# A change to a kernel

A Trainium2 kernel in raw Bass. Each change is traced through the code before it is run; then its result is given, and at the end why.

## The inputs

From the reference program:

~~~python
D_MODEL = 2048
BATCH = 1
SEQ = 256
DEPTH = 1
DEC_BATCH = 8
DEC_SEQ = 4
PAST_LEN = 256
PAGE_SIZE = 128
GDN_HEADS = 8
GDN_DK = 128
GDN_DV = 128
GDN_CONV = 4
GDN_CHUNK = 64
GDN_QK_W = GDN_HEADS * GDN_DK
GDN_V_W = GDN_HEADS * GDN_DV
DSA_HEADS = 8
DSA_KV_HEADS = 2
DSA_HEAD_DIM = 128
IDX_HEADS = 8
IDX_DIM = 64
IDX_SCALE = IDX_HEADS ** -0.5 * IDX_DIM ** -0.5
DSA_TOPK = 256
Q_BLOCK = 128
ROPE_THETA = 500000.0
ROPE_FRACTION = 4
D_FF = 5632
FFN_CONV = 3
NORM_EPS = 1e-6
kernel_name = "hybrid_gdn_dsa_convffn_decode_step"
~~~

The reference program's inputs, by name, type and shape:

~~~text
x_prompt: float32 [1, 256, 2048]
x_sample: float32 [8, 4, 2048]
c_prompt: float32 [1, 2048]
c_sample: float32 [8, 2048]
cache_k: float32 [1, 20, 128, 2, 128]
cache_v: float32 [1, 20, 128, 2, 128]
cache_idx_k: float32 [1, 20, 128, 64]
page_table: int32 [8, 2]
state_gdn: float32 [1, 8, 8, 128, 128]
state_gdn_conv: float32 [1, 8, 3, 3072]
state_ffn_conv: float32 [1, 8, 2, 11264]
w_ada: float32 [1, 2048, 12288]
b_ada: float32 [1, 12288]
g_norm1: float32 [1, 2048]
w_in: float32 [1, 2048, 10328]
w_gdn_conv: float32 [1, 4, 3072]
a_log: float32 [1, 8]
dt_bias: float32 [1, 8]
g_gdn_norm: float32 [1, 128]
w_gdn_out: float32 [1, 1024, 2048]
w_dsa_out: float32 [1, 1024, 2048]
w_o: float32 [1, 2048, 2048]
g_norm2: float32 [1, 2048]
w_up: float32 [1, 2048, 11264]
w_ffn_conv: float32 [1, 3, 11264]
b_ffn_conv: float32 [1, 11264]
w_down: float32 [1, 5632, 2048]
g_final: float32 [2048]
~~~

## The kernel

This version passes the check below. Parts that the changes do not touch are left out, as marked.

~~~python
from contextlib import ExitStack
import numpy as np
import concourse.bass as bass
from concourse import mybir
P = 128
D_MODEL, SEQ, DB, TS = 2048, 256, 8, 4
PAGE, PAST, NPOOL = 128, 256, 20
H, DK, CONV = 8, 128, 4
QH, KV, HD = 8, 2, 128
IH, ID = 8, 64
D_FF, FCONV = 5632, 3
ROPE_THETA, EPS = 500000.0, 1e-6
NS = DB * TS
N = SEQ + NS
NC = 1 + DB
NCP = NC + NC % 2
# ... lines 17 to 21 left out
QKV_T, Z_T, DSA_T = 3 * H, H, 16
# ... lines 23 to 26 left out
LV = 7
L_S = PAST + TS
TOPK_P, TOPK_S = min(256, SEQ // 4), min(256, L_S // 4)
IDX_SCALE = IH ** -0.5 * ID ** -0.5
NEG_MASK, NEG_TAKEN, BIG = -2.0e38, -3.0e38, 1.0e30
# ... lines 32 to 42 left out
PHASES = [("ada1", 2 * KT // CT * (KT // KS)), ("small", KT // KS), ("dsa", DSA_T // CT * (KT // KS)), ("z", Z_T // CT * (KT // KS)),
# ... lines 44 to 58 left out
UNITS = KV + QH
# ... lines 60 to 64 left out
def in_slot(j):
    n, s = divmod(j, KT // KS)
    if N_DSA <= n < N_Z:
        return BASE["dsa"] + D_ORDER[n - N_DSA] * (KT // KS) + s
# ... lines 69 to 78 left out
TB = 4
# ... lines 80 to 82 left out
TURN_COL = 4 * P - CT * TB * NCP
# ... lines 84 to 94 left out
    total, at, gaps = sum(w[k] for k in FILL), 0, [[] for _ in range(NPOS)]
# ... lines 96 to 104 left out
def mix_slot(j):
    kind, i = KIND[j]
    if kind == "A":
        return BASE["ada2"] + TB * (KT // KS) * (i // KT) + i % KT // KS
# ... lines 109 to 133 left out
def constants():
    f = np.float32
    c = {}
    c["ident"] = np.eye(P, dtype=f)
    c["ones"] = np.ones((P, P), f)
    j, i = np.meshgrid(np.arange(P), np.arange(P), indexing="ij")
    c["neg"] = np.where(i >= j, 0.0, -BIG).astype(f)
    c["lev"] = np.stack([((i >> (l + 1)) == (j >> (l + 1))) & (((i >> l) & 1) == 1) & (((j >> l) & 1) == 0)
                         for l in range(LV)], 1).astype(f)
    hj, js, hi_, is_ = j // NS, j % NS, i // NS, i % NS
    same = (hj == hi_) & (js % DB == is_ % DB)
    tj, ti = js // DB, is_ // DB
# ... lines 146 to 154 stand in the diff
    rot_m = np.zeros((P, 2, P), f)
    for n, d in enumerate((HD, ID)):
        rot = d // 4
        half = rot // 2
        inv = (f(ROPE_THETA) ** (-np.arange(half, dtype=f) * f(2.0 / rot))).astype(f)
        ang = (pos[None, :] * inv[:, None]).astype(f)
        cos, sin = np.cos(ang).astype(f), np.sin(ang).astype(f)
# ... lines 162 to 164 left out
            tab[o:o + half, 2 * n + 1] = tab[o + half:o + rot, 2 * n + 1] = sin
            for a in range(half):
                rot_m[o + half + a, n, o + a] = -1.0
                rot_m[o + a, n, o + half + a] = 1.0
    c["rope"], c["rotm"] = tab, rot_m
# ... lines 170 to 189 stand in the diff
DEAD = ("rope", "rotm", "causal", "causal_s")
def decoder_step(nc, A, O):
    f32, f32r, i32 = mybir.dt.float32, mybir.dt.float32r, mybir.dt.int32
    ALU, ACT, AX = mybir.AluOpType, mybir.ActivationFunctionType, mybir.AxisListType
    ds = bass.ds
    ctx = ExitStack()
    with ctx:
        base0 = ((nc.sbuf_base + 31) // 32) * 32
        class Place:
            def __init__(self, at):
                self.at = at
            def take(self, name, shape, dt=f32):
                size = 4 * int(np.prod(shape[1:]))
                t = nc.alloc_sbuf_tensor_at(name, shape, dt, offset=self.at)
                self.at += (size + 31) // 32 * 32
                return t
        fixed = Place(base0)
        consts_at = fixed.at
        consts = fixed.take("consts", [P, sum(CONST_SIZE.values())])
        cv, off = {}, 0
        for name, size in CONST_SIZE.items():
            if name == DEAD[0]:
                dead_at = (consts_at + 4 * off + 31) // 32 * 32
                dead_end = consts_at + 4 * (off + sum(CONST_SIZE[d] for d in DEAD))
            cv[name] = consts[:, off:off + size]
            off += size
# ... lines 216 to 222 stand in the diff
        causal_s, sel, eps_c, one_c = cv["causal_s"], cv["sel"], cv["eps"], cv["one"]
        vec = fixed.take("vec", [P, V_ALL])
        ada = fixed.take("ada", [P, 6 * KT, NC])
        c_f = fixed.take("c_f", [P, KT, NCP])
        ptab = fixed.take("ptab", [1, DB * (PAST // PAGE)], i32)
# ... lines 228 to 262 left out
        dsa = pl.take("dsa", [P, DSA_T, N])
        small_at = pl.at
        ikk = pl.take("ikk", [P, N])
        sm_iw = pl.take("sm_iw", [H, N])
# ... lines 267 to 269 left out
        ip = Place(in_at)
        ccx = ip.take("ccx", [P, QKV_T, NS])
        ctmp = ip.take("ctmp", [P, QKV_T, DB])
        wk_s = Place(ip.at).take("wk_s", [P, L_S])
        wsel = Place(ip.at + 4 * 272).take("wsel", [P, 2, P])
        ctl = ip.take("ctl", [P, QKV_T, HI_S])
        cpt = ip.take("cpt", [P, QKV_T, CONV - 1])
        ik_c = Place(ip.at).take("ik_c", [P, DB // 2, L_S])
        cy = ip.take("cy", [P, 2, CT, N])
        rt = ip.take("rt", [P, CT, N])
        bias_p = ip.take("bias_p", [P, P + SEQ])
        bias_s = ip.take("bias_s", [P, L_S])
        s_p = ip.take("s_p", [P, P + SEQ])
        s_s = ip.take("s_s", [P, L_S])
        p_t = ip.take("p_t", [P, 3, P])
        stat = ip.take("stat", [P, 4, 3])
        vtok = ip.take("vtok", [P, 2, KV * HD])
        vtok_s = ip.take("vtok_s", [P, KV * HD])
        pn = ip.take("pn", [P, NS])
        pn_t = ip.take("pn_t", [P, P])
        o_n = ip.take("o_n", [P, 2, P])
# ... lines 291 to 307 stand in the diff
        sm_b = zp.take("sm_b", [H, N])
        sm_t = zp.take("sm_t", [H, 2, N])
        rel = zp.take("rel", [P, 4, SEQ])
# ... lines 311 to 317 stand in the diff
        hs = Place(ht_at).take("hs", [P, KT, NS])
        np_.at += 4 * HB * N
        hf = np_.take("hf", [P, HB, SEQ])
        amul = np_.take("amul", [P, KT, NC])
        gp = Place(ring_at + 2 * 4 * KS * CT * P)
# ... lines 323 to 331 left out
        sqs = sq_.take("sqs", [P, 2 * H, NS])
# ... lines 333 to 335 left out
        rows_q = Place(gq.at).take("rows_q", [H, 4, H, NS])
# ... lines 337 to 387 left out
        hcx = fh.take("hcx", [P, 2 * FT, NS])
        htmp = Place(ht_at).take("htmp", [P, 2 * FT, DB])
        for q_ in (pl, gq, tp, fh):
            assert q_.at <= nc.sbuf_usable_end, (q_.at, nc.sbuf_usable_end)
        bank = [ctx.enter_context(nc.psum_tensor(f"bank{i}", [P, 512], f32)) for i in range(8)]
# ... lines 393 to 415 left out
        G = {n: sem("gdn_" + n) for n in (
            "pe rq tr sq ssq ln rowm e dec kend nv t bt xs us s1c r1 o rs on ot og oh ol spout").split()}
        Q = {n: sem("quad_" + n) for n in "pe kqv e dec nv t bt xs ksc r us o rs on up og oh ol".split()}
        sin, sout = [sem("quad_sin0"), sem("quad_sin1")], [sem("quad_sout0"), sem("quad_sout1")]
        g_steps = ["bc", "kt", "vt"] + [f"{n}{l}" for l in range(LV) for n in ("x", "dt")] + ["u0", "s1", "ks", "u1", "s2"]
# ... lines 421 to 424 left out
        X = {n: sem("dsa_" + n) for n in (
            "load raw rot rotd v l8 iwt iwd sw idx rel acc iqm sidx srel ssc newk ikl kvl vt vtd clr qm "
# ... lines 427 to 490 left out
        def _(sp):
# ... lines 492 to 498 left out
            def load_four(r, use, at, k):
                sp.wait_ge(raw_free[r], use + 1)
                sp.dma_start(raw_m[r], A["stream"][ds(at, TB, step=KT // KS), :, k * CT * P:(k + 1) * CT * P].rearrange("s p n -> p s n")).then_inc(raw_in[r], 16)
# ... lines 502 to 509 left out
            def gather_kv(k):
# ... lines 511 to 513 left out
                sp.dma_start(v_c[:, b, g, :],
                              A["cv"][ds(pid, 1), :, :].rearrange("s p n -> (s p) n")).then_inc(X["kvl"], 16)
# ... lines 516 to 597 left out
        def _(act):
# ... lines 599 to 773 left out
            for n in range(1, N_IN + 1):
# ... lines 775 to 779 left out
                elif n - 1 < N_QKV or n == N_IN:
                    if n - 1 == N_Z:
                        act.wait_ge(X["acc"], 2 * IH)
# ... lines 783 to 789 left out
                if n == 2:
                    act.wait_ge(X["iwt"], 1)
                    A_(iw_t[:, :, :].rearrange("p c n -> p (c n)"), bank[6][:, 0:2 * IH], ACT.Copy, scale=IDX_SCALE)
                    A_(iwc[:, :], bank[6][:, 2 * IH:2 * IH + 2], ACT.Copy, scale=IDX_SCALE).then_inc(X["iwd"], 1)
                if n == 3:
                    rows_b()
                if n == 4:
                    act.wait_ge(X["rotd"], 3)
                    for s_ in range(2):
                        act.dma_start(iq_sw[ID * s_:ID * (s_ + 1), :, :],
                                      dsa[ID * (1 - s_):ID * (2 - s_), 12:12 + IH // 2, SEQ:]).then_inc(X["sw"], 16)
                    act.dma_start(O["ik"], ikk[0:ID, :]).then_inc(out_done, 16)
                if n == 5:
# ... lines 803 to 805 left out
                    A_(vtok_s[0:NS, :], bank[5][0:NS, 0:KV * HD], ACT.Copy).then_inc(X["vtd"], 1)
                    act.wait_ge(X["rotd"], 4)
                    act.dma_start(O["k"], dsa[:, QH:QH + KV, :].rearrange("p k n -> p (k n)")).then_inc(out_done, 16)
                    act.dma_start(O["v"], dsa[:, QH + KV:QH + 2 * KV, :].rearrange("p k n -> p (k n)")).then_inc(out_done, 16)
# ... lines 810 to 823 left out
                if n == 7:
                    for s_ in range(2):
                        act.wait_ge(X["sidx"], s_ + 1)
                        A_(rel_s[:, s_, :], bank[6 + s_][:, 0:L_S], ACT.Relu).then_inc(X["srel"], 1)
# ... lines 828 to 858 left out
            def pair_act(u, k):
# ... lines 860 to 862 left out
                if k in range(2, 2 + 2 * LV, 2):
                    l = (k - 2) // 2
                    act.wait_ge(G["pe"], g_pe(u, f"x{l}"))
                    if l == 0:
                        act.wait_ge(G["bt"], LV * u + 2)
# ... lines 868 to 1041 left out
        def _(dve):
            V = nc.vector
            T_, S_, STT, CP = V.tensor_tensor, V.tensor_scalar, V.scalar_tensor_tensor, V.tensor_copy
            row = lambda a: a.rearrange("p k n -> p (k n)")
            def cond_copy(n):
# ... lines 1047 to 1049 left out
                CP(cond_2[n % 2][:, :], bank[2 * (n % 2)][:, 0:CT * P]).then_inc(cond_cp, 1)
# ... lines 1051 to 1066 left out
            def scale_x(q):
                xq = x[:, 4 * q:4 * q + 4, :]
                T_(xq, xq, bank[7][:, 0:N].unsqueeze(1).to_broadcast([P, 4, N]), ALU.mult).then_inc(xr_ready, 1)
# ... lines 1070 to 1117 left out
            of_b16 = lambda a: a.unsqueeze(2).to_broadcast([P, KT, TS, DB])
            def second_scale():
                STT(amul[:, :, :], ada[:, 4 * KT:5 * KT, :], 1.0, vec[:, V_G2:V_G2 + KT].unsqueeze(2).to_broadcast([P, KT, NC]), ALU.add, ALU.mult)
                dve.drain()
            def second_samples(ks, count):
                T_(hs_p[:, ks, :], hs[:, ks, :], bank[7][:, SEQ:N].unsqueeze(1).to_broadcast([P, count, NS]), ALU.mult)
                dve.drain()
                sh = ada[:, 3 * KT + ks.start:3 * KT + ks.stop, 1:NC].unsqueeze(2).to_broadcast([P, count, TS, DB])
# ... lines 1126 to 1133 left out
            def second_norm():
                ka, kb = slice(0, 4), slice(4, KT)
# ... lines 1136 to 1152 left out
            bc4 = lambda a, s: a.to_broadcast(s)
            def cos_part(n):
# ... lines 1155 to 1160 left out
                if n == 0:
                    CP(sm_a[:, :], bank[1][0:H, 0:N])
                    CP(sm_b[:, :], bank[1][32:32 + H, 0:N])
                    CP(sm_iw[:, :], bank[1][64:64 + H, 0:N])
# ... lines 1165 to 1177 left out
            def rows_part():
                dve.wait_ge(row_act, 1)
                STT(sm_t[:, 1, :], sm_t[:, 0, :], 0.0, sm_a[:, :], ALU.max, ALU.add)
                S_(sm_b[:, :], sm_b[:, :], 1.0, None, ALU.add)
                dve.drain()
                V.memset(sm_t[:, 0, :], 1.0)
                S_(sm_t[:, 1, :], sm_t[:, 1, :], heads_v[:, 0:1], -1.0, ALU.mult, ALU.mult)
                V.reciprocal(rows[:, 1, :], sm_b[:, :])
                dve.drain()
                for c in range(2):
                    V.tensor_tensor_scan(rows[:, 0, c * P:(c + 1) * P], sm_t[:, 0, 0:P], sm_t[:, 1, c * P:(c + 1) * P], 0.0,
                                         ALU.mult, ALU.add)
                CP(rows[:, 0, SEQ:SEQ + DB], sm_t[:, 1, SEQ:SEQ + DB])
                for t in range(1, TS):
# ... lines 1192 to 1195 left out
                for c in range(2):
                    S_(rows[:, 3, c * P:(c + 1) * P], rows[:, 0, c * P:(c + 1) * P], rows[:, 0, (c + 1) * P - 1:(c + 1) * P], None, ALU.subtract)
                T_(rows[:, 3, SEQ:].rearrange("p (t b) -> p t b", b=DB), rows[:, 0, SEQ:].rearrange("p (t b) -> p t b", b=DB),
                   rows[:, 0, N - DB:N].unsqueeze(1).to_broadcast([H, TS, DB]), ALU.subtract).then_inc(row_dve, 1)
            def accumulate(m):
                dve.wait_ge(X["rel"], m + 1)
                c, h_ = divmod(m, IH)
                out_ = sc_p[:, 0:P] if c == 0 else sc_p[:, P:]
                in_, w_ = rel[:, m % 4, 0:P if c == 0 else SEQ], iw_t[:, c, h_:h_ + 1]
                if h_ == 0:
                    S_(out_, in_, w_, None, ALU.mult)
                else:
                    STT(out_, in_, w_, out_, ALU.mult, ALU.add)
                dve.drain()
# ... lines 1210 to 1223 stand in the diff
                for s_, w_, t8 in which:
                    V.max(out=t8, in_=w_ if r else s_)
                dve.drain()
                for s_, w_, t8 in which:
                    V.match_replace(out=w_, in_to_replace=t8, in_values=w_ if r else s_, imm_value=NEG_TAKEN)
# ... lines 1229 to 1235 left out
            def prompt_bias():
                T_(wk_p[:, :], wk_p[:, :], sc_p[:, :], ALU.not_equal)
                dve.drain()
                S_(sc_p[:, 0:P], causal[:, 0, 0:P], 0.0, None, ALU.is_gt)
                S_(sc_p[:, P:], causal[:, 1, :], 0.0, None, ALU.is_gt)
                dve.drain()
                T_(wk_p[:, :], wk_p[:, :], sc_p[:, :], ALU.mult)
                dve.drain()
                S_(bias_p[:, :], wk_p[:, :], BIG, -BIG, ALU.mult, ALU.add)
                dve.drain()
            def sample_bias():
                s_, w_, t8 = sets[2]
                V.max(out=t8, in_=w_)
                dve.drain()
                V.memset(t8[:, TOPK_S - TOPK_P:], -NEG_TAKEN)
                dve.drain()
                V.match_replace(out=w_, in_to_replace=t8, in_values=w_, imm_value=NEG_TAKEN)
# ... lines 1253 to 1255 left out
                S_(s_, causal_s, 0.0, None, ALU.is_gt)
                dve.drain()
                T_(w_, w_, s_, ALU.mult)
                dve.drain()
                S_(bias_s[:, :], w_, BIG, -BIG, ALU.mult, ALU.add)
# ... lines 1261 to 1268 stand in the diff
                dve.wait_ge(X["s"], u + 1)
                if u < KV:
                    T_(s_s[:, :], bank[4][:, 0:L_S], bias_s[:, :], ALU.add)
                    dve.drain()
                    V.tensor_reduce(stat[:, 2, 2:3], s_s[:, :], AX.X, ALU.max)
                    dve.drain()
                    S_(stat[:, 0, 2:3], stat[:, 2, 2:3], -(HD ** -0.5), None, ALU.mult)
# ... lines 1276 to 1278 left out
                    T_(pn[:, :].rearrange("p (t b) -> p t b", b=DB), s_s[:, PAST:].unsqueeze(2).to_broadcast([P, TS, DB]),
                       cv["pnm"].rearrange("p (t b) -> p t b", b=DB), ALU.mult)
# ... lines 1281 to 1285 left out
                V.tensor_reduce(stat[:, 2, 0:1], s_p[:, 0:P], AX.X, ALU.max)
                V.tensor_reduce(stat[:, 2, 1:2], s_p[:, P:], AX.X, ALU.max)
                dve.drain()
                S_(stat[:, 0, 0:2], stat[:, 2, 0:2], -(HD ** -0.5), None, ALU.mult)
                dve.drain()
# ... lines 1291 to 1300 stand in the diff
            def out_part(u):
                dve.wait_ge(X["o"], u + 1)
                if u < KV:
                    V.reciprocal(stat[:, 3, 2:3], stat[:, 1, 2:3])
                    dve.drain()
                    S_(o_n[:, 0, :], bank[6][:, 0:P], stat[:, 3, 2:3], None, ALU.mult)
                else:
                    V.reciprocal(stat[:, 3, 0:2], stat[:, 1, 0:2])
                    dve.drain()
                    for c in range(2):
                        S_(o_n[:, c, :], bank[6][:, c * P:(c + 1) * P], stat[:, 3, c:c + 1], None, ALU.mult)
                dve.drain()
                dve.sem_inc(X["on"], 1)
            def keep_part(u):
                dve.wait_ge(X["ot"], u + 1)
                if u < KV:
                    ps = bank[7][:, 0:P].rearrange("p (h n) -> p h n", h=hg_)
                    hi_ = do_r[:, hg_ * u:hg_ * (u + 1), SEQ:]
                    CP(hi_, ps)
# ... lines 1320 to 1322 left out
                else:
                    h = u - KV
                    CP(do_r[:, h, 0:SEQ], bank[7][:, 0:SEQ])
# ... lines 1326 to 1329 left out
            def history():
                dve.wait_ge(const_in, 80)
                h0, h1, h2 = (ccx[:, :, m * DB:(m + 1) * DB] for m in range(CONV - 1))
                wq = lambda w_: vec[:, V_WC + w_ * QKV_T:V_WC + (w_ + 1) * QKV_T].unsqueeze(2).to_broadcast([P, QKV_T, DB])
# ... lines 1334 to 1367 left out
            def sample_rows():
                dve.wait_ge(row_act, 2)
                for m in range(4):
                    T_(rows_q[:, m, :, :], rows[:, m, SEQ:].unsqueeze(1).to_broadcast([H, H, NS]),
                       sel[0:H, :].unsqueeze(2).to_broadcast([H, H, NS]), ALU.mult)
                for c in range(2):
                    S_(em[:, c, :], sel[0:H, :], rows[:, 2, c * P + P - 1:c * P + P], None, ALU.mult)
                dve.drain()
                dve.sem_inc(G["rq"], 1)
            def head_rows(u):
                for hh in range(2):
                    last = S_(rows_m[:, hh, :], rows[:, 0, 0:SEQ], sel[0:H, 2 * u + hh:2 * u + hh + 1], None, ALU.mult)
                last.then_inc(G["rowm"], 1)
            def first_tables():
                dve.wait_ge(G["tr"], 1)
                CP(tb[:, 0:4, :].rearrange("p m n -> p (m n)"), bank[6][:, 0:4 * NT])
                CP(eend[:, :], bank[6][:, P:P + H * DB + 2 * H])
                CP(rows[:, 3, 0:SEQ], rows_q[:, 0, :, :].rearrange("p h n -> p (h n)"))
                dve.drain()
                head_rows(0)
                S_(tb[:, T_NE, :], tb[:, T_E, :], -1.0, None, ALU.mult)
                for s in range(2):
                    S_(fb[:, s, :], cv["bcol"], t_q(T_F, s), None, ALU.mult)
                dve.drain()
            def last_tables():
                dve.wait_ge(G["ln"], 1)
                T_(tb[:, T_D, :], ik_t[:, :], tb[:, T_B, :], ALU.mult)
                S_(tb[:, T_C, :], tb[:, T_C, :], DK ** -0.5, None, ALU.mult)
                dve.drain()
            def mix_clear():
                V.memset(bank[2][:, 0:CT * P], 0.0).then_inc(cond_cp, 1)
# ... lines 1399 to 1410 stand in the diff
            dve.sem_inc(conv_z, 1)
            sin_part(0)
            cos_part(1)
            rows_part()
            sin_part(1)
# ... lines 1416 to 1422 stand in the diff
            accumulate(0)
            accumulate(1)
            sin_part(3)
            for m in range(2, IH):
                accumulate(m)
            for m in range(KV):
                CP(kt_c[:, :, m, PAST:L_S], dsa[:, QH + m, SEQ:].rearrange("p (t b) -> p b t", b=DB))
            dve.drain()
            dve.sem_inc(X["newk"], 1)
            accumulate(IH)
            accumulate(IH + 1)
            dve.wait_ge(X["sw"], 32)
            for u in range(2):
                pr = slice(ID * u, ID * (u + 1))
                CP(ik_c[pr, :, PAST:L_S], ikk[pr, SEQ:].rearrange("p (t q u) -> p q u t", q=DB // 2, u=2)[:, :, u, :])
                iqm_half(u)
                accumulate(IH + 2 + 2 * u)
                accumulate(IH + 3 + 2 * u)
            dve.drain()
            dve.sem_inc(X["iqm"], 1)
            accumulate(2 * IH - 2)
            accumulate(2 * IH - 1)
# ... lines 1445 to 1457 left out
            T_(sc_s[:, :], bank[6][:, 0:L_S], causal_s, ALU.min)
# ... lines 1459 to 1493 left out
            def mix_copy(g):
# ... lines 1495 to 1497 left out
                CP(cond_t[:, :], bank[2][:, 0:CT * P]).then_inc(cond_cp, 1)
            def mix_bias(g):
                t = 2 * KT + CT * TB * g
                qc = lambda a: a.rearrange("p (q c) n -> p q c n", c=CT)
                dve.wait_ge(cond_done, 2 * KT // CT + g + 1)
                T_(qc(ada[:, t:t + CT * TB, :]),
                   bank[7][:, TURN_COL:TURN_COL + CT * TB * NCP].rearrange("p (c q n) -> p q c n", c=CT, q=TB)[:, :, :, 0:NC],
                   qc(vec[:, V_BADA + t:V_BADA + t + CT * TB].unsqueeze(2).to_broadcast([P, CT * TB, NC])), ALU.add).then_inc(ada_free, 1)
# ... lines 1506 to 1514 left out
            def pair_scale(u):
                dve.wait_ge(G["rs"], u + 1)
                for ch in range(4):
                    S_(o_t[:, ch, :], o_t[:, ch, :], rsq[:, ch:ch + 1], t_p(T_C, u, ch), ALU.mult, ALU.mult)
# ... lines 1519 to 1531 left out
            def level_mask(l):
                T_(bt[:, l % 2, :, :], ch4(bank[6][:, :]), lev[:, l, :].unsqueeze(1).to_broadcast([P, 4, P]), ALU.mult).then_inc(G["bt"], 1)
            def pair_dve(u, k):
                if k == 0:
                    dve.wait_ge(G["pe"], g_pe(u, "bc"))
                    for ch in range(4):
                        last = STT(dec[:, ch, :], bank[3][:, ch * P:(ch + 1) * P], t_p(T_GC, u, ch), cv["neg"], ALU.subtract, ALU.min)
                    last.then_inc(G["e"], 1)
                    dve.wait_ge(G["pe"], g_pe(u, "kt"))
                    for ch in range(4):
                        last = S_(kend[:, ch, :], bank[4][:, ch * P:(ch + 1) * P], t_p(T_F, u, ch), None, ALU.mult)
# ... lines 1543 to 1572 left out
                if k == 17:
                    dve.wait_ge(G["pe"], g_pe(u, "s1"))
                    CP(st_p[:, :, :].rearrange("p h n -> p (h n)"), bank[3][:, 0:2 * P]).then_inc(G["s1c"], 1)
# ... lines 1576 to 1602 left out
            def quad_dve(s, k):
                col = lambda m: bank[7][:, m * P:(m + 1) * P]
                if k == 0:
                    dve.wait_ge(Q["pe"], q_pe(s, "kt"))
                    STT(e_s[:, :], col(0), t_q(T_GC, s), cv["neg_s"], ALU.subtract, ALU.min).then_inc(Q["e"], 1)
# ... lines 1608 to 1615 left out
                    T_(bt_s[:, :, :], col(1).unsqueeze(1).to_broadcast([P, 2, P]), lev_s, ALU.mult).then_inc(Q["bt"], 1)
                if k == 1:
                    dve.wait_ge(Q["pe"], q_pe(s, "vt"))
                    S_(nv_s[:, :], col(0), t_q(T_N, s), None, ALU.mult).then_inc(Q["nv"], 1)
# ... lines 1620 to 1626 left out
                if k == 9:
                    dve.wait_ge(Q["pe"], q_pe(s, "kss", 3))
                    CP(ks_c[:, :, :].rearrange("p m n -> p (m n)"), bank[7][:, 0:2 * P]).then_inc(Q["ksc"], 1)
# ... lines 1630 to 1636 left out
                if k == 14:
                    dve.wait_ge(Q["rs"], s + 1)
                    S_(o_s[:, :], o_s[:, :], rsq_s[:, :], t_q(T_C, s), ALU.mult, ALU.mult).then_inc(Q["on"], 1)
# ... lines 1640 to 1784 left out
        def _(pe):
            MM = nc.tensor.matmul
            row = lambda a: a.rearrange("p k n -> p (k n)")
            def tr(out, in_, n):
                return nc.tensor.transpose(out, in_, ident[0:n, 0:n])
# ... lines 1790 to 1792 left out
            def cond(n, s_):
# ... lines 1794 to 1797 left out
                for k in range(KS):
                    last = MM(bank[2 * (n % 2)][32 * k:32 * k + NCP, 0:CT * P], c_f[:, s_ * KS + k, :], raw[r][:, k, :],
                              start=(s_ == 0), stop=(s_ == KT // KS - 1))
                last.then_inc(raw_free[r], 1)
            def cond_four(j, g, k):
# ... lines 1803 to 1806 left out
                for q in range(TB):
                    last = MM(bank[2][32 * q:32 * q + NCP, 0:CT * P], c_f[:, k, :], raw_m[r][:, q, :], start=(k == 0), stop=(k == KT - 1))
                last.then_inc(raw_free[r], 1)
            def turn(n):
# ... lines 1811 to 1814 left out
                for c in range(CT):
                    last = MM(bank[2 * bs + 1][:, (2 * c + q) * NCP:(2 * c + q + 1) * NCP], cond_2[n % 2][:, c * P:(c + 1) * P],
                              cv["fold1"], start=True, stop=True)
# ... lines 1818 to 1853 left out
            def norm_part(n, s_):
                pe.wait_ge(sq_ready, 4 + (n - 1) * KT + s_ + 1)
                MM(bank[7][:, 0:N], ones, sq[:, s_ % 2, :], start=(s_ == 0), stop=(s_ == KT - 1)).then_inc(sq_used, 1)
# ... lines 1857 to 1859 left out
            def first_sum(q):
                pe.wait_ge(sq_sum, q + 1)
                last = MM(bank[7][:, 0:N], ones, sq1[:, 4 * q, :], start=(q == 0), stop=(q == 3))
# ... lines 1863 to 1881 left out
                    ins = MM(bank[4 + c][:, 0:N], rotm[:, kind, :], rt[:, c, :], start=True, stop=True)
                ins.then_inc(X["rot"], 1)
            def weights_t():
                pe.wait_ge(X["l8"], 1)
# ... lines 1886 to 1892 stand in the diff
                pe.wait_ge(X["v"], 1)
                pe.wait_ge(X["rotd"], 4)
                for c in range(2):
                    for m in range(KV):
                        tr(bank[4][:, (c * KV + m) * P:(c * KV + m + 1) * P], dsa[:, QH + KV + m, c * P:(c + 1) * P], P)
                for m in range(KV):
                    ins = tr(bank[5][0:NS, m * P:(m + 1) * P], dsa[:, QH + KV + m, SEQ:], P)
                ins.then_inc(X["vt"], 1)
            def index_unit(m):
# ... lines 1902 to 1906 left out
                c, h_ = divmod(m, IH)
                pr = slice(ID * (h_ % 2), ID * (h_ % 2) + ID)
                w_ = P if c == 0 else SEQ
                MM(bank[6 + m % 2][:, 0:w_], dsa[pr, 12 + h_ // 2, c * P:(c + 1) * P], ikk[pr, 0:w_],
                   start=True, stop=True).then_inc(X["idx"], 1)
            def index_samples():
                pe.wait_ge(X["rel"], 2 * IH)
# ... lines 1914 to 1922 stand in the diff
                for hg in range(2):
                    ins = MM(bank[6][:, 0:L_S], wsel[:, hg, :], rel_s[:, hg, :], start=(hg == 0), stop=(hg == 1))
                ins.then_inc(X["ssc"], 1)
            def unit_scores(u):
                if u < KV:
                    pe.wait_ge(X["qm"], u + 1)
# ... lines 1929 to 1937 stand in the diff
                    MM(bank[4][:, 0:P], dsa[:, h, 0:P], kt_h[:, 0:P], start=True, stop=True)
                    ins = MM(bank[4][:, P:P + SEQ], dsa[:, h, P:SEQ], kt_h[:, 0:SEQ], start=True, stop=True)
                ins.then_inc(X["s"], 1)
            def unit_turn(u):
                pe.wait_ge(X["p"], u + 1)
                if u < KV:
                    pe.wait_ge(X["pn"], u + 1)
                    for g in range(2):
                        tr(bank[5][:, g * P:(g + 1) * P], s_s[:, g * P:(g + 1) * P], P)
                    ins = tr(bank[5][0:NS, 2 * P:3 * P], pn[:, :], P)
                else:
                    for c in range(3):
                        ins = tr(bank[5][:, c * P:(c + 1) * P], s_p[:, c * P:(c + 1) * P], P)
                ins.then_inc(X["pt"], 1)
            def unit_values(u):
# ... lines 1953 to 1962 stand in the diff
                    vt = lambda c: vtok[:, c, kv * HD:(kv + 1) * HD]
                    pe.wait_ge(X["pts"], h + 1)
                    MM(bank[6][:, 0:P], p_t[:, 0, :], vt(0), start=True, stop=True)
                    MM(bank[6][:, P:2 * P], p_t[:, 1, :], vt(0), start=True, stop=False)
                    ins = MM(bank[6][:, P:2 * P], p_t[:, 2, :], vt(1), start=False, stop=True)
                ins.then_inc(X["o"], 1)
            def unit_back(u):
# ... lines 1970 to 1977 stand in the diff
                pe.wait_ge(G["rq"], 1)
                pe.wait_ge(X["end"], UNITS)
                for m in range(4):
                    for c in range(2):
                        tr(bank[6][:, m * NT + c * H:m * NT + (c + 1) * H], rows[:, m, c * P:(c + 1) * P], H)
                    for s in range(2):
                        MM(bank[6][:, m * NT + 2 * H + s:m * NT + 2 * H + s + 1],
                           rows_q[:, m, 4 * s:4 * s + 4, :].rearrange("p h n -> p (h n)"), ones[0:H, 0:1], start=True, stop=True)
                MM(bank[6][:, P:P + H * DB].rearrange("p (h b) -> p h b", h=H), ones[0:H, :], rows_q[:, T_E, :, NS - DB:], start=True, stop=True)
                MM(bank[6][:, P + H * DB:P + H * DB + 2 * H], ones[0:H, :], em[:, :, :].rearrange("p c h -> p (c h)"),
                   start=True, stop=True).then_inc(G["tr"], 1)
            def token_sums(part):
# ... lines 1990 to 1994 left out
                for h in range(H):
                    MM(bank[7][:, m * NT + c * H + h:m * NT + c * H + h + 1], sqp[:, t + h, c * P:(c + 1) * P], ones[:, 0:1],
                       start=True, stop=True)
                ins = MM(bank[7][:, m * NT + 2 * H + c:m * NT + 2 * H + c + 1],
                         sqs[:, t + 4 * c:t + 4 * c + 4, :].rearrange("p h n -> p (h n)"), ones[:, 0:1], start=True, stop=True)
# ... lines 2000 to 2052 left out
            def fill_turn(g, done):
# ... lines 2054 to 2057 left out
                for c in range(CT):
                    last = MM(bank[7][:, TURN_COL + c * TB * NCP:TURN_COL + (c + 1) * TB * NCP], cond_t[:, c * P:(c + 1) * P],
                              cv["folds"], start=True, stop=True)
# ... lines 2061 to 2083 left out
            def pair_back(u):
                pe.wait_ge(G["on"], u + 1)
                for ch in range(4):
                    ins = tr(blk(5, ch), o_t[:, ch, :], P)
                ins.then_inc(G["ot"], 1)
            def pair_pe(u, k):
# ... lines 2090 to 2111 left out
                if k in range(2, 2 + 2 * LV, 2):
                    l = (k - 2) // 2
                    pe.wait_ge(G["t"], (LV + 1) * u + l + 1)
                    pe.wait_ge(G["bt"], LV * u + l + 1)
# ... lines 2116 to 2118 left out
                if k in range(3, 3 + 2 * LV, 2):
                    l = (k - 3) // 2
                    pe.wait_ge(G["xs"], LV * u + l + 1)
                    if l == 0:
                        pe.wait_ge(G["bt"], LV * u + 2)
# ... lines 2124 to 2131 left out
                if k == 16:
                    pe.wait_ge(G["t"], (LV + 1) * (u + 1))
# ... lines 2134 to 2164 left out
            def quad_pe(s, k):
                v2 = lambda a, b: a.rearrange("p m (t b) -> p m t b", b=DB)[:, :, :, b]
                if k == 0:
# ... lines 2168 to 2175 left out
                    tr(blk(7, 3), kqv[:, 0, :], P).then_inc(Q["pe"], 1)
                if k == 1:
                    pe.wait_ge(Q["bt"], s + 1)
                    tr(blk(7, 0), kqv[:, 2, :], P).then_inc(Q["pe"], 1)
# ... lines 2180 to 2200 left out
                if k == 10:
                    pe.wait_ge(Q["ksc"], s + 1)
                    tr(blk(7, 2), ks_c[:, 0, :], P)
                    tr(blk(7, 3), ks_c[:, 1, :], P).then_inc(Q["pe"], 1)
# ... lines 2205 to 2210 left out
                if 13 <= k < 21:
# ... lines 2212 to 2216 left out
                    pr = slice(NS * (m // 2), NS * (m // 2 + 1))
# ... lines 2218 to 2220 left out
                if k == 21:
                    pe.wait_ge(Q["up"], 8 * s + 8)
                    pe.wait_ge(Q["on"], s + 1)
                    tr(blk(7, 0), o_s[:, :], P).then_inc(Q["pe"], 1)
# ... lines 2225 to 2286 left out
def kernel(**inputs):
    import concourse.bacc as bacc
    from concourse.bass_utils import run_bass_kernel_spmd
    I = {k: np.asarray(v) for k, v in inputs.items()}
# ... lines 2291 to 2358 left out
    ip, isa = split(tokens(o["ik"], 1))
# ... lines 2360 to 2369 left out
~~~

## The check

Each version is built for the chip and then run in the instruction-level simulator with its race detector on. The run must end, and the outputs must be finite and agree with the reference within bounds. A version can fail by a data race, a semaphore race, a deadlock, NaN or inf, wrong values, a read of memory that it has not written, or a refusal by the build. The simulator fills memory that was never written with NaN and refuses most reads of bytes that still belong to an earlier tile.

## Change 1, to the kernel above

~~~diff
--- before.py
+++ after.py
@@ -146,9 +146,9 @@
     c["neg_s"] = np.where(same & (ti >= tj), 0.0, -BIG).astype(f)
     c["lev_s"] = np.stack([same & ((ti >> 1) == (tj >> 1)) & ((ti & 1) == 1) & ((tj & 1) == 0),
                            same & ((ti >> 1) == 1) & ((tj >> 1) == 0)], 1).astype(f)
-    c["pnm"] = (np.arange(P)[:, None] % DB == np.arange(NS)[None, :] % DB).astype(f)
-    mb = (np.arange(NS)[None, :] % DB == np.arange(DB)[:, None]).astype(f)
-    c["maskb"] = np.broadcast_to(mb[None], (P, DB, NS)).copy()
+    row_c, row_t, row_b = np.arange(P) // NS, np.arange(P) % DB // 2, np.arange(P) % 2
+    row_n = row_t * DB + 2 * row_c + row_b
+    c["pnm"] = (row_n[:, None] % DB == np.arange(NS)[None, :] % DB).astype(f)
     c["bcol"] = (np.arange(P)[:, None] % DB == np.arange(DB)[None, :]).astype(f)
     pos = np.concatenate([np.arange(SEQ), PAST + np.repeat(np.arange(TS), DB)]).astype(f)
     tab = np.zeros((P, 4, N), f)
@@ -170,20 +170,19 @@
     q = np.arange(P)[:, None, None] + P * np.arange(2)[None, :, None]
     c["causal"] = np.where(np.arange(SEQ)[None, None, :] <= q, -NEG_TAKEN, NEG_MASK).astype(f)
     cs = np.full((P, L_S), -NEG_TAKEN, f)
-    t = np.arange(P) % NS // DB
-    cs[:, PAST:] = np.where(np.arange(TS)[None, :] <= t[:, None], -NEG_TAKEN, NEG_MASK)
+    cs[:, PAST:] = np.where(np.arange(TS)[None, :] <= row_t[:, None], -NEG_TAKEN, NEG_MASK)
     c["causal_s"] = cs
     sel = np.zeros((P, H), f)
     sel[:H] = np.eye(H)
     c["sel"] = sel
-    c["tsel"] = (np.arange(P)[:, None] % NS == np.arange(NS)[None, :]).astype(f)
+    c["tsel"] = (row_n[:, None] == np.stack([row_n[NS * q:NS * q + DB] for q in range(DB // 2)]).reshape(-1)[None, :]).astype(f)
     c["folds"], c["fold1"] = np.zeros((P, TB, NCP), f), np.zeros((P, NCP), f)
     for g in range(TB):
         c["folds"][32 * g:32 * g + NCP, g] = c["fold1"][32 * g:32 * g + NCP] = np.eye(NCP)
     c["eps"] = np.full((P, 1), EPS, f)
     c["one"] = np.ones((P, 1), f)
     return c
-CONST_SIZE = {"ident": P, "ones": P, "folds": TB * NCP, "fold1": NCP, "eps": 1, "one": 1, "neg": P, "lev": LV * P, "neg_s": P, "lev_s": 2 * P, "pnm": NS, "maskb": DB * NS,
+CONST_SIZE = {"ident": P, "ones": P, "folds": TB * NCP, "fold1": NCP, "eps": 1, "one": 1, "neg": P, "lev": LV * P, "neg_s": P, "lev_s": 2 * P, "pnm": NS,
               "bcol": DB, "rope": 4 * N, "rotm": 2 * P, "causal": 2 * SEQ, "causal_s": L_S,
               "sel": H, "tsel": NS}
 CONST_1 = 2 * P + (TB + 1) * NCP + 2
@@ -216,7 +215,6 @@
         ident, ones = cv["ident"], cv["ones"]
         lev = cv["lev"].rearrange("p (l i) -> p l i", l=LV)
         lev_s = cv["lev_s"].rearrange("p (l i) -> p l i", l=2)
-        maskb = cv["maskb"].rearrange("p (b i) -> p b i", b=DB)
         rope = cv["rope"].rearrange("p (m n) -> p m n", m=4)
         rotm = cv["rotm"].rearrange("p (m n) -> p m n", m=2)
         causal = cv["causal"].rearrange("p (c k) -> p c k", c=2)
@@ -291,17 +289,17 @@
         iw_t = ip.take("iw_t", [P, 2, IH])
         iwc = ip.take("iwc", [P, 2])
         top8 = ip.take("top8", [P, 3, 8])
-        lhs8 = Place(ip.at).take("lhs8", [IH, IH, NS])
-        iq_sw = Place(ip.at + 4 * IH * NS).take("iq_sw", [P, IH // 2, NS])
-        rel_s = Place(ip.at + 4 * (IH + IH // 2) * NS).take("rel_s", [P, 2, L_S])
-        q_m = ip.take("q_m", [P, DB, QH // KV, NS])
+        lhs8 = Place(ip.at).take("lhs8", [IH, 2, P])
         sc_s = ip.take("sc_s", [P, L_S])
+        iq_sw = ip.take("iq_sw", [P, IH // 2, NS])
+        rel_s = ip.take("rel_s", [P, 2, L_S])
+        q_m = ip.take("q_m", [P, 2, P])
         assert ip.at <= qkv_at, (ip.at, qkv_at)
         jp = Place(qkv_at)
         kt_c = jp.take("kt_c", [P, DB, KV, L_S])
-        p_tm = jp.take("p_tm", [P, 2, DB, P])
+        wk_p = jp.take("wk_p", [P, P + SEQ])
+        p_tm = jp.take("p_tm", [P, 2, 2, P])
         sc_p = jp.take("sc_p", [P, P + SEQ])
-        wk_p = Place(jp.at - 4 * (P + SEQ) - 4 * 2 * DB * P).take("wk_p", [P, P + SEQ])
         assert jp.at <= z_at
         zp = Place(z_at)
         sm_a = zp.take("sm_a", [H, N])
@@ -311,7 +309,7 @@
         assert zp.at <= dsa_at
         tp = Place(tail_at)
         v_c = tp.take("v_c", [P, DB, PAST // PAGE, KV * HD])
-        iqm = tp.take("iqm", [P, 2, DB // 2, IH // 2, NS])
+        iqm = tp.take("iqm", [P, 2, P])
         np_ = Place(rows_at)
         sq = np_.take("sq", [P, 2, N])
         ht_at = np_.at
@@ -1210,14 +1208,12 @@
                 dve.sem_inc(X["acc"], 1)
             def iqm_half(u):
                 pr = slice(ID * u, ID * (u + 1))
-                mb = maskb[pr, :, :].rearrange("p (q u) n -> p q u n", u=2)[:, :, u, :]
                 for same in (1, 0):
                     v_ = u if same else 1 - u
                     src = dsa[pr, 12:12 + IH // 2, SEQ:] if same else iq_sw[pr, :, :]
-                    for hg in range(2):
-                        out_ = iqm[pr, hg, :, :, :].rearrange("p q (k v) n -> p q k v n", v=2)[:, :, :, v_, :]
-                        T_(out_, src[:, 2 * hg:2 * hg + 2, :].unsqueeze(1).to_broadcast([ID, DB // 2, 2, NS]),
-                           mb.unsqueeze(2).to_broadcast([ID, DB // 2, 2, NS]), ALU.mult)
+                    for g in range(2):
+                        CP(iqm[pr, g, :].rearrange("p (c k v t b) -> p c k v t b", c=DB // 2, k=2, v=2, b=2)[:, :, :, v_, :, u],
+                           src[:, 2 * g:2 * g + 2, :].rearrange("p k (t c b) -> p c k t b", c=DB // 2, b=2)[:, :, :, :, u])
             sets = [(sc_p[:, 0:P], wk_p[:, 0:P], top8[:, 0, :]), (sc_p[:, P:], wk_p[:, P:], top8[:, 1, :]),
                     (sc_s[:, :], wk_s[:, :], top8[:, 2, :])]
             def take_eight(r, which):
@@ -1261,8 +1257,9 @@
                 dve.drain()
             hg_ = QH // KV
             def mask_q(kv):
-                T_(q_m[:, :, :, :], dsa[:, hg_ * kv:hg_ * (kv + 1), SEQ:].unsqueeze(1).to_broadcast([P, DB, hg_, NS]),
-                   maskb.unsqueeze(2).to_broadcast([P, DB, hg_, NS]), ALU.mult)
+                for b in range(2):
+                    CP(q_m[:, b, :].rearrange("p (c h t b) -> p c h t b", c=DB // 2, h=hg_, b=2)[:, :, :, :, b],
+                       dsa[:, hg_ * kv:hg_ * (kv + 1), SEQ:].rearrange("p h (t c b) -> p c h t b", c=DB // 2, b=2)[:, :, :, :, b])
                 dve.drain()
                 dve.sem_inc(X["qm"], 1)
             def scores_part(u):
@@ -1291,10 +1288,9 @@
                 dve.sem_inc(X["m"], 1)
             def mask_p(u):
                 dve.wait_ge(X["pt"], u + 1)
-                for g in range(2):
-                    T_(p_tm[:, g, :, :].rearrange("p b (h n) -> p b h n", h=hg_),
-                       bank[5][:, g * P:(g + 1) * P].rearrange("p (h n) -> p h n", h=hg_).unsqueeze(1).to_broadcast([P, DB, hg_, NS]),
-                       maskb.unsqueeze(2).to_broadcast([P, DB, hg_, NS]), ALU.mult)
+                for b in range(2):
+                    CP(p_tm[:, :, b, :].rearrange("p g (j b) -> p g j b", b=2)[:, :, :, b],
+                       bank[5][:, 0:2 * P].rearrange("p (g j b) -> p g j b", g=2, b=2)[:, :, :, b])
                 CP(pn_t[0:NS, :], bank[5][0:NS, 2 * P:3 * P])
                 dve.drain()
                 dve.sem_inc(X["ptm"], 1)
@@ -1399,12 +1395,18 @@
             dve.wait_ge(const_in, 64)
             cos_part(0)
             dve.sem_inc(small_done, 1)
-            T_(lhs8[:, :, :], sm_iw[:, SEQ:].unsqueeze(1).to_broadcast([IH, IH, NS]),
-               sel[0:IH, :].unsqueeze(2).to_broadcast([IH, IH, NS]), ALU.mult)
+            for g in range(2):
+                for c in range(DB // 2):
+                    T_(lhs8[:, g, :].rearrange("p (c h t b) -> p c h t b", c=DB // 2, h=hg_, b=2)[:, c, :, :, :],
+                       sm_iw[:, SEQ:].rearrange("p (t c b) -> p c t b", c=DB // 2, b=2)[:, c, :, :].unsqueeze(1).to_broadcast([IH, hg_, TS, 2]),
+                       sel[0:IH, 4 * g:4 * g + 4].unsqueeze(2).unsqueeze(3).to_broadcast([IH, hg_, TS, 2]), ALU.mult)
             dve.drain()
             dve.sem_inc(X["l8"], 1)
             V.memset(vtok_s[:, :], 0.0)
             V.memset(pn_t[:, :], 0.0)
+            V.memset(q_m[:, :, :], 0.0)
+            V.memset(p_tm[:, :, :, :], 0.0)
+            V.memset(iqm[:, :, :], 0.0)
             V.memset(ccx[:, :, HI_S:], 0.0)
             dve.drain()
             dve.sem_inc(X["clr"], 1)
@@ -1416,7 +1418,8 @@
             cos_part(2)
             dve.wait_ge(X["iwd"], 1)
             for hg in range(2):
-                S_(wsel[:, hg, :].rearrange("p (h n) -> p h n", h=hg_), cv["tsel"].unsqueeze(1).to_broadcast([P, hg_, NS]),
+                S_(wsel[:, hg, :].rearrange("p (c h n) -> p c h n", h=hg_, n=DB),
+                   cv["tsel"].rearrange("p (c n) -> p c n", n=DB).unsqueeze(2).to_broadcast([P, P // NS, hg_, DB]),
                    iwc[:, hg:hg + 1], None, ALU.mult)
             sin_part(2)
             cos_part(3)
@@ -1886,7 +1889,7 @@
                 for c in range(2):
                     tr(bank[6][:, c * IH:(c + 1) * IH], sm_iw[:, c * P:(c + 1) * P], IH)
                 for hg in range(2):
-                    ins = MM(bank[6][:, 2 * IH + hg:2 * IH + hg + 1], lhs8[:, 4 * hg:4 * hg + 4, :].rearrange("p h n -> p (h n)"),
+                    ins = MM(bank[6][:, 2 * IH + hg:2 * IH + hg + 1], lhs8[:, hg, :],
                              ones[0:IH, 0:1], start=True, stop=True)
                 ins.then_inc(X["iwt"], 1)
             def values_t():
@@ -1914,9 +1917,8 @@
                 pe.wait_ge(X["iqm"], 1)
                 pe.wait_ge(X["ikl"], 16 * DB * (PAST // PAGE))
                 for hg in range(2):
-                    for q in range(DB // 2):
-                        ins = MM(bank[6 + hg][:, 0:L_S], iqm[:, hg, q, :, :].rearrange("p h n -> p (h n)"), ik_c[:, q, :],
-                                 start=(q == 0), stop=(q == DB // 2 - 1))
+                    for c in range(DB // 2):
+                        ins = MM(bank[6 + hg][NS * c:NS * (c + 1), 0:L_S], iqm[:, hg, NS * c:NS * (c + 1)], ik_c[:, c, :], start=True, stop=True)
                     ins.then_inc(X["sidx"], 1)
             def sample_scores():
                 pe.wait_ge(X["srel"], 2)
@@ -1929,9 +1931,10 @@
                     if u == 0:
                         pe.wait_ge(X["newk"], 1)
                         pe.wait_ge(X["kvl"], 16 * 2 * DB * (PAST // PAGE))
-                    for b in range(DB):
-                        ins = MM(bank[4][:, 0:L_S], q_m[:, b, :, :].rearrange("p h n -> p (h n)"), kt_c[:, b, u, :],
-                                 start=(b == 0), stop=(b == DB - 1))
+                    for b in range(2):
+                        for c in range(DB // 2):
+                            ins = MM(bank[4][NS * c:NS * (c + 1), 0:L_S], q_m[:, b, NS * c:NS * (c + 1)], kt_c[:, 2 * c + b, u, :],
+                                     start=(b == 0), stop=(b == 1))
                 else:
                     h = u - KV
                     kt_h = dsa[:, QH + h // (QH // KV), :]
@@ -1953,10 +1956,14 @@
                 if u < KV:
                     pe.wait_ge(X["ptm"], u + 1)
                     pe.wait_ge(X["vtd"], 1)
+                    rows_c = lambda c: slice(NS * c, NS * (c + 1))
                     for g in range(2):
-                        for b in range(DB):
-                            MM(bank[6][:, 0:P], p_tm[:, g, b, :], v_c[:, b, g, u * HD:(u + 1) * HD], start=(g == 0 and b == 0), stop=False)
-                    ins = MM(bank[6][:, 0:P], pn_t[:, :], vtok_s[:, u * HD:(u + 1) * HD], start=False, stop=True)
+                        for b in range(2):
+                            for c in range(DB // 2):
+                                MM(bank[6][rows_c(c), 0:P], p_tm[:, g, b, rows_c(c)], v_c[:, 2 * c + b, g, u * HD:(u + 1) * HD],
+                                   start=(g == 0 and b == 0), stop=False)
+                    for c in range(DB // 2):
+                        ins = MM(bank[6][rows_c(c), 0:P], pn_t[:, rows_c(c)], vtok_s[:, u * HD:(u + 1) * HD], start=False, stop=True)
                 else:
                     h = u - KV
                     kv = h // (QH // KV)
@@ -1970,8 +1977,13 @@
                 pe.wait_ge(X["on"], u + 1)
                 if u:
                     pe.wait_ge(X["end"], u)
-                for c in range(1 if u < KV else 2):
-                    ins = tr(bank[7][:, c * P:(c + 1) * P], o_n[:, c, :], P)
+                if u < KV:
+                    for h in range(QH // KV):
+                        ins = MM(bank[7][:, NS * h:NS * (h + 1)], o_n[:, 0, :],
+                                 ident.rearrange("p (c h t b) -> p h t c b", h=QH // KV, t=TS, b=2)[:, h, :, :, :], start=True, stop=True)
+                else:
+                    for c in range(2):
+                        ins = tr(bank[7][:, c * P:(c + 1) * P], o_n[:, c, :], P)
                 ins.then_inc(X["ot"], 1)
             def token_rows():
                 pe.wait_ge(row_act, 2)
~~~

### Trace

1. The hunks in order.
- Constants: `pnm`, `causal_s` and `tsel` are reindexed by `row_n` and `row_t`. `maskb` leaves `c`, `CONST_SIZE` and the views.
- Input region: `lhs8` [8,2,128] now lies under `sc_s`. `iq_sw`, `rel_s` and `q_m` [P,2,128] get separate bytes.
- `qkv_at`: `wk_p` is separate, `p_tm` is [P,2,2,128] and `sc_p` moves. Tail: `iqm` is [P,2,128].
- DVE: `iqm_half`, `mask_q` and `mask_p` become copies. `lhs8` and `wsel` are built in a new order, with three new memsets before `X["clr"]`.
- PE: `lhs8` operand; index, score and value matmuls on 32-column tiles in banks 6, 7, 4 and 6; permuted `unit_back` into bank 7.

2. Row order. Row r is 32c + 8h + 2t + b, from `row_c = r // 32`, `row_t = r % 8 // 2`, `row_b = r % 2`. Its token is `row_t * DB + 2 * row_c + row_b`, with batch 2c+b. Row 0 gives token 0, row 45 (c=1, h=1, t=2, b=1) gives 16+2+1 = 19, and row 127 gives 24+6+1 = 31. The `causal_s` limit uses t=row_t, and `pnm` compares batches by modulo 8. Both agree with `pn`, whose columns are `(t b)`.

3. Index weights. `lhs8[i,g,(c h t b)]` is `sm_iw[i, t,c,b] * sel[i,4g+h]`, so the product with ones yields the weight of head 4g+h for that token, in the row order above. Each T_ has shape [8,4,4,2], three free dims, as `mix_bias` already uses. `hg_` is assigned in the same function before these statements execute.

4. `tsel` column 8q+j is the token of row 32q+j. For q=1, j=5 (t=2, b=1) it is 19. `wsel` repeats each group of eight over h, shape [P,4,4,8], so output row (c,h,t,b) sums every row whose token matches, times `iwc`. That is the head sum, replicated over the four query heads. Right.

5. `iqm`. For u=0, same=1, `src` is `dsa[0:64, 12:16]` and v_=0. The destination `[:, :, :, v_, :, u]` is [64,4,2,4] and the source slice `p c k t` at b=0 is [64,4,2,4]. With same=0, `iq_sw` gives the other head, v_=1. For u=1 partitions 64..127 fill b=1. `ik_c[pr, q]` holds batch 2q+u in half u. A b=0 row thus contracts only with partitions 0..63, provided the other half is zero, which `V.memset(iqm[:, :, :], 0.0)` ensures before the drain.

6. Index matmuls: c=0..3 write bank 6+hg, partitions 0, 32, 64, 96, each `start=True` with N=260. The Trainium skill's PSUM page says `first_mm` clears the bank only over the quadrants written, so no group loses another's bits. M=32 and the start partition selects the column tile; `cond` already writes at 32k. All 128 rows are covered before `rel_s` is read.

7. Scores. `q_m[:,b,:]` receives [P,4,4,4] at parity b and the other parity stays zero from the memset. For b=0, c=0..3 start with `kt_c[:,2c]`; for b=1 they add `kt_c[:,2c+1]`. Could b=0's interleaved starts wipe a partial sum? Each start is the first write in its own quadrant and b=1 never starts. For kv=1 the copies touch the same parity positions, so the zeros survive.

8. Values. `mask_p` copies bank 5 columns (g,j,b) to `p_tm[:, g, b, 2j+b]`. The matmul for (g,b,c) takes columns 32c..32c+31 with `v_c[:,2c+b,g]`. Starts occur only at g=0, b=0, once per quadrant. The later three passes and the `pn_t` pass accumulate. The last `pn_t` matmul (c=3) carries the increment through `ins`, and MATMULs complete in order on this engine by the TensorE page of the Trainium skill.

9. Are the zeros in `p_tm` preserved? From `qkv_at`, `kt_c` takes 16640 bytes, `wk_p` 1536 (to 18176), `p_tm` 2048 (to 20224), and `sc_p` runs to 21760. `wk_p`, written by match_replace after the memset, previously shared `p_tm`'s bytes; now it does not. The old end was 26368, so the region shrinks.

10. Are the zeros in `q_m` preserved? With X the old `ip.at`: `sc_s` X..X+1056 (padded), `iq_sw` to X+1568, `rel_s` to X+3648, `q_m` to X+4672. The old end was X+5152. `iq_sw` and `rel_s`, written after the memset, miss `q_m`. `lhs8` occupies X..X+1024 under `sc_s`. PE reads it before `X["iwt"]`, ACT then raises `iwd`, DVE waits `iwd`, and only much later writes `sc_s`. Closed.

11. Do the early memsets strike bytes another engine still uses? They follow `cos_part(0)`, which reads the small projection's result, so first-norm reads precede it. The old code wrote `lhs8` at X there, but `p_tm` and `iqm` were first written later. Earlier users of the `qkv_at` and tail bytes are in omitted lines, so this stays a residual risk with no printed conflict.

12. Reuse across units: could `mask_q(1)` or `mask_p(1)` overwrite what PE still reads for unit 0? The copies sit where the multiplies sat, signalling the same `qm` and `ptm`. `mask_p(1)` waits `pt` 2, issued by PE; the call order of `unit_turn` and `unit_values` is omitted, and the hunk moves none of it.

13. `unit_back`. `ident` viewed as `p h t c b` at h gives columns 32c+8h+2t+b in order (t,c,b), so output column 32h + 8t+2c+b is the required token, and `keep_part` reads `(h n)` correctly. The rhs is [P,4,4,2] with strides 2, 32, 1 while the output is flat [P,32]. The element counts match at 32, and three free dims are encodable. Whether the builder insists on equal shapes is not shown; elsewhere `rows_q` is paired with a rearranged output. Multiplying by 1.0 and zeros changes no value materially.

14. Constants. Removing `maskb` drops 1024 bytes, a multiple of 32, so the rounding of `dead_at` is unchanged. `CONST_1` covers only the entries before `neg`, so it is unaffected. All printed uses of `maskb` are replaced.

15. Weighing: the mapping is consistent end to end. The riskiest access is reuse of zeros in `p_tm` by the value matmuls, closed by `wk_p = jp.take(...)` giving separate bytes. Remaining doubts are the flat output in `unit_back` and the earlier owners of the memset bytes. The forecast is a pass.

Verdict before the run: it passes the check (chance of passing: 80 in 100).

### Result

The version passed the check. It also gave the right result on a Trainium2 chip.

## Why change 1 passed

A near version failed with a data race:

~~~text
RaceCondition: Single-core race (core 0)
READ(lhs8_106) without proper synchronization with prior op WRITE(q_m_109) which is DVE instruction #81, but this READ is only synchronized with DVE instructions through #78.
Prior Instruction I-5581 : DVE Memset out=[dt.float32@q_m_109_set:[[256, 128], [1, 256]]] mode=Const constant=0 
Current Instruction I-9354 :  PE Matmult out=[dt.float32@bank6_set+16:[[512, 128], [1, 1]]] in=[dt.float32@consts_49_set+128:[[3976, 8], [1, 1]], dt.float32@lhs8_106_set:[[256, 8], [1, 128]]] start_tensor_calc=True stop_tensor_calc=True tile_size=(32, 128) tile_position=(0, 0) 
~~~

From that version to this one:

~~~diff
--- before.py
+++ after.py
@@ -291,12 +291,12 @@
         top8 = ip.take("top8", [P, 3, 8])
         lhs8 = Place(ip.at).take("lhs8", [IH, 2, P])
-        iq_sw = Place(ip.at + 4 * IH * NS).take("iq_sw", [P, IH // 2, NS])
-        rel_s = Place(ip.at + 4 * (IH + IH // 2) * NS).take("rel_s", [P, 2, L_S])
+        sc_s = ip.take("sc_s", [P, L_S])
+        iq_sw = ip.take("iq_sw", [P, IH // 2, NS])
+        rel_s = ip.take("rel_s", [P, 2, L_S])
         q_m = ip.take("q_m", [P, 2, P])
-        sc_s = ip.take("sc_s", [P, L_S])
         assert ip.at <= qkv_at, (ip.at, qkv_at)
         jp = Place(qkv_at)
         kt_c = jp.take("kt_c", [P, DB, KV, L_S])
-        wk_p = Place(jp.at).take("wk_p", [P, P + SEQ])
+        wk_p = jp.take("wk_p", [P, P + SEQ])
         p_tm = jp.take("p_tm", [P, 2, 2, P])
         sc_p = jp.take("sc_p", [P, P + SEQ])
~~~

The place most easily broken is the early zeroing of `q_m`. DVE raises `X["l8"]` before `V.memset(q_m[:, :, :], 0.0)`, and PE's `weights_t` waits on `X["l8"]` and then reads `lhs8`. Nothing orders that memset before or after the read, so the two buffers need separate bytes.

With X as the offset where `lhs8` starts, `lhs8` covers X to X+1024. `sc_s = ip.take(...)` now reserves X to X+1056, which pushes `iq_sw` to X+1056, `rel_s` to X+1568 and `q_m` to X+3648. `sc_s` may share with `lhs8` because its write comes after DVE waits `X["iwd"]`, which ACT raises after waiting `X["iwt"]`.

In the near version none of the three earlier places advanced `ip.at`, so `q_m` also took X to X+1024. The message names that pair: the memset I-5581 is DVE instruction #81, and the matmul I-9354 is synchronized only through #78. The deciding rule, that engines order only through semaphores, is on the Trainium skill's architecture page; the message applies it.

The same hunk gives `wk_p` its own 1536 bytes before `p_tm`. In the near version both began at the same offset, so top-k writes to `wk_p` would likely have destroyed the zeros of `p_tm`; not run.

The trace in hindsight. The forecast was right. Step 10 decided it: its offsets recount, with `lhs8` ending at X+1024 and `q_m` running from X+3648 to X+4672. It never put the memset against PE's read of `lhs8` as a question, though its ranges answer it. Step 9 closed the second overlap, `wk_p` with `p_tm`, which the near version has and which the kernel before the change also had, where `p_tm` held no early zeros.

Step 11 left earlier owners of the memset bytes to omitted lines, and step 12 left the call order of `unit_turn` and `unit_values`. Step 13 left open the flat [P,32] output against a three-dimensional operand. The checker accepted all three, and the chip gave the right result.

To carry over. When multiplied masks become zeros written once and early, check that each zeroed buffer shares no bytes with one another engine still reads after an already raised semaphore, nor with one rewritten before the zeros are used.
